# A change to a kernel

A Trainium2 kernel in raw Bass. Each change is traced through the code before it is run; then its result is given, and at the end why.

## The inputs

From the reference program:

~~~python
D_MODEL = 1024
BATCH = 1
SEQ = 256
DEPTH = 1
CHUNK = 64
EPS = 1e-6
D_CONV = D_MODEL
CONV_K = 31
SSM_EXPAND = 2
D_INNER = SSM_EXPAND * D_MODEL
SSM_HEADDIM = 64
SSM_HEADS = D_INNER // SSM_HEADDIM
SSM_GROUPS = 4
SSM_HPG = SSM_HEADS // SSM_GROUPS
SSM_STATE = 128
SSM_CONV_K = 4
N_BRANCHES = 2
IN_GLU = 2 * D_CONV
IN_Z = D_INNER
IN_XBC = D_INNER + 2 * SSM_GROUPS * SSM_STATE
IN_DT = SSM_HEADS
IN_GATE = N_BRANCHES * D_MODEL
D_IN_PROJ = IN_GLU + IN_Z + IN_XBC + IN_DT + IN_GATE
MOE_GROUPS = 8
MOE_EXPERTS_PER_GROUP = 8
N_EXPERTS = MOE_GROUPS * MOE_EXPERTS_PER_GROUP
MOE_TOP_K = 2
D_FF_EXPERT = D_MODEL // 2
MOE_BLOCK = 128
DEPTH_2 = 2
MLA_HEADS = 8
MLA_NOPE = 64
MLA_ROPE = 32
MLA_QK = MLA_NOPE + MLA_ROPE
MLA_V = 64
MLA_Q_RANK = 384
MLA_KV_RANK = 256
ROPE_BASE = 10000.0
Q_BLOCK = 128
GLA_HEADS = 4
GLA_DK = 64
GLA_DV = 128
GLA_GATE_RANK = 16
GLA_TAU = 16.0
GLA_CHUNK = 64
S5_CH = 512
S5_GROUP = 16
S5_GROUPS = S5_CH // S5_GROUP
S5_STATE = 64
def setup_inputs(seed=0):
    out = dict(first_inputs(seed))
    for name, value in second_inputs(seed + 1).items():
        if name != "x":
            out[name + "_2"] = value
    return out
def setup_inputs(seed=0):
    import zlib
    import numpy as np
    out = dict(_drawn_inputs(seed))
    spreads = {}
    factors = {'norm1_g': 7.474,
     'cv_dw_b': 8.0,
     'cv_ln_g': 8.0,
     'cv_ln_b': 8.0,
     'ssm_conv_b': 8.0,
     'd_skip': 99.575,
     'ssm_norm_g': 8.0,
     'b_grp': 8.0,
     'b_er': 7.026,
     'norm1_g_2': 2.864,
     'mla_q_norm_g_2': 8.0,
     'mla_kv_norm_g_2': 8.0,
     'mla_q_head_g_2': 8.0,
     'mla_k_head_g_2': 8.0,
     'gla_b_gate_2': 2.951,
     'gla_out_g_2': 5.898,
     's5_lam_re_2': 64.0,
     's5_lam_im_2': 16.573,
     's5_b_re_2': 31.744,
     's5_b_im_2': 31.768,
     's5_c_re_2': 32.36,
     's5_c_im_2': 32.544,
     's5_log_dt_2': 21.202,
     's5_b_glu_2': 58.622,
     'gate_b_2': 8.0,
     'norm2_g_2': 4.143}
    for name, (base, spread) in spreads.items():
        noise = np.random.default_rng([zlib.crc32(name.encode()), seed]).standard_normal(out[name].shape)
        drawn = base * np.exp(spread * noise) if base else spread * noise
        out[name] = jnp.asarray(drawn.astype(out[name].dtype))
    for name, factor in factors.items():
        out[name] = (out[name] * factor).astype(out[name].dtype)
    return out
~~~

## The kernel

This version passes the check below. Parts that the changes do not touch are left out, as marked.

~~~python
from contextlib import ExitStack
import numpy as np
import concourse.bass as bass
from concourse import mybir
F32 = mybir.dt.float32
I32 = mybir.dt.int32
U32 = mybir.dt.uint32
F32R = mybir.dt.float32r
ALU = mybir.AluOpType
ACT = mybir.ActivationFunctionType
AX = mybir.AxisListType
D = 1024
T = 256
# ... lines 14 to 17 left out
NMORE = NBLK - NEAR
# ... lines 19 to 27 left out
PAR = [("c", 8), ("bada", 48), ("n1g", 8), ("cw", 248), ("cb", 8), ("lng", 8), ("lnb", 8), ("sw", 96), ("sb", 24),
       ("dtb", 1), ("alog", 1), ("dsk", 16), ("sng", 16), ("n2g", 8), ("fg", 8)]
# ... lines 30 to 33 left out
CONST = [("ident", 128), ("ones", 128), ("amask", 128), ("lmask", 128), ("before", 128), ("iota", 256), ("upto", 64),
         ("kthr", 8), ("shift", 1), ("m64", 64), ("first", 2), ("id32", 32), ("cos", 32), ("sin", 32), ("index", 1)]
ROWS = [("brt", 72), ("qhg0", 96), ("khg0", 96), ("qhg1", 96), ("khg1", 96)]
def offsets(table):
    at, out = 0, {}
    for name, width in table:
        out[name] = (at, width)
# ... lines 41 to 46 stand in the diff
    "mm_pt": ("mm_x", 24), "mm_spread": ("mm_rt", 2), "ginv": ("tail", 24), "mm_q": ("x_turned", 8),
    "cut_high": ("fallen", 32), "cut_low": ("pos", 2), "oc_high": ("logits", 1), "oc_low": ("dst", 2),
    "mid_mean": ("neg", 2), "mid_inverse": ("dv", 2), "out_half": ("group_sum", 2), "demodulated": ("asg", 2), "ff_high": ("high", 16), "ff_low": ("low", 16), "mm_ff": ("mm_tail", 24),
# ... lines 50 to 52 left out
    "gqk": ("mod", 12), "h_mid": ("mu", 1), "h_out": ("n1_scaled", 8), "uc_sum": ("pads", 2), "head_sum": ("pads", 3), "expert_end0": ("par", 16), "expert_end1": ("x", 16), "expert_end2": ("const", 16), "hid_low": ("rest", 1), "hid_sq": ("taps", 8), "hid_sum": ("cs_parts", 1),
# ... lines 54 to 56 left out
class Line:
    def __init__(self, e, sem):
        self.e, self.sem, self.count, self.last = e, sem, {}, None
# ... lines 60 to 66 left out
    def done(self, ins, sem=None):
        sem = self.sem if sem is None else sem
        n = self.count[sem.name] = self.count.get(sem.name, 0) + 1
        ins.then_inc(sem, 1)
        self.last = (sem, n)
        return self.last
class Ring:
    def __init__(self, e, banks, named, emptied):
        self.e, self.banks, self.open, self.named, self.emptied = e, list(banks), set(), named, emptied
    def take(self, name):
        b = next(b for b in self.banks if b not in self.open)
# ... lines 78 to 87 left out
class Kernel:
    def __init__(self, nc, ctx, a, out):
# ... lines 90 to 93 left out
        self.pb = single + [self.pair[:, i, :] for i in range(2)] + [ctx.enter_context(nc.psum_tensor(f"pb{i}", [128, 512], F32)) for i in range(4, 8)]
# ... lines 95 to 98 left out
        self.par_t, self.const_t, self.rows_t = self.sb("par", [128, pn]), self.sb("const", [128, cn]), self.sb("rows", [128, rn])
        self.par = lambda name: self.par_t[:, po[name][0]:po[name][0] + po[name][1]]
# ... lines 101 to 107 left out
            self.ring = first.enter_context(nc.sbuf_tensor("ring", [128, NSLOT, 4096], F32))
            self.ar = first.enter_context(nc.sbuf_tensor("ar", [128, 93, 256], F32))
        self.raw = self.sb("raw", [128, 2, 4096], F32R)
        self.parts = self.sb("parts", [128, 4, 4096], F32R)
# ... lines 112 to 116 left out
        self.held, self.bank = {}, {}
    def sb(self, name, shape, dt=F32):
        return self.ctx.enter_context(self.nc.sbuf_tensor(name, shape, dt))
    def s(self, name):
        name = AFTER[name][0] if name in AFTER else name
        if name not in self.sems:
            self.sems[name] = self.ctx.enter_context(self.nc.semaphore(f"s_{name}"))
        return self.sems[name]
    def at(self, name, n):
        return self.s(name), AFTER[name][1] + n if name in AFTER else n
# ... lines 127 to 132 left out
    def slot(self, i, shape):
# ... lines 134 to 159 left out
        ins = e.matmul(k.pb[SUMS][:, tt:tt + 1], k.tiles(85 + g % 2, 1)[:, 0, 128 * tt:128 * tt + 128], k.con("ones")[:, 0:1],
                       start=(first and tt == 0), stop=(last and tt == 1))
# ... lines 162 to 168 left out
    at = ADDED[name]
# ... lines 170 to 175 left out
    at, sums = ADDED[name], k.tiles(89, 1)[:, 0, :]
# ... lines 177 to 185 left out
def group_square(k, o, m, x):
    if m % 4 == 0 and m >= 8:
        o.e.wait_ge(*k.at("group_summed", m // 4 - 1))
    elif m % 4 and m >= 3:
        before = m - 2 if (m - 2) % 4 else m - 3
        o.e.wait_ge(*k.at("group_added", 3 * (before // 4) + before % 4))
# ... lines 192 to 234 left out
        for _ in range(fills_at(p)):
# ... lines 236 to 252 left out
def mixer_slot(k, e, what, i, shape):
    n = LOADS.index((what, i))
    e.wait_ge(*k.at(f"slot{n % 4}", 16 * (n // 4 + 1)))
    return k.slot(n % 4, shape)
def mixer_sp(k, e):
    a, w_in = k.a, k.a["w_in"]
    e.dma_start(k.par_t[:, :], a["par"]).then_inc(k.s("par"), 16)
    e.dma_start(k.h[:, :, :], a["xT"].rearrange("(k p) n -> p k n", p=128)).then_inc(k.s("x"), 16)
    e.dma_start(k.const_t[:, :], a["const"]).then_inc(k.s("const"), 16)
    for n, (what, i) in enumerate(LOADS):
        if n >= 4:
            e.wait_ge(*mixer_used(k, *LOADS[n - 4]))
        c0 = {"ada": 512 * i, "a": 512 * i, "b": 1024 + 512 * i, "x": 4096 + 512 * i, "dt": 0, "f": 2048 + 512 * i if i < 4 else 5152 + 512 * i}[what]
        wide = 128 if what == "dt" else 512
        w = {"ada": a["w_ada"], "dt": a["w_dt"]}.get(what, w_in)
        e.dma_start(k.slot(n % 4, [128, 8, wide]), w_tile(w, 0, 8, c0, c0 + wide)).then_inc(k.s(f"slot{n % 4}"), 16)
    for n, (what, i) in enumerate(TAIL_LOADS):
        if n < 2:
            e.wait_ge(*mixer_used(k, *last_in_slot(n)))
        else:
            e.wait_ge(*k.at("low", 2 * n - 2))
# ... lines 274 to 276 left out
        e.dma_start(k.slot(n % 2, [128, 16, 256] if what == "ssm" else [128, 8, 512]), src).then_inc(k.s(f"raw{n % 2}"), 16)
    e.wait_ge(*k.at("mm_tail", 8))
    e.dma_start(k.flat(33, 576).rearrange("p (k n) -> p k n", n=72), a["w_rt"].rearrange("(k p) n -> p k n", p=128)).then_inc(k.s("w_rt"), 16)
# ... lines 280 to 306 left out
        e.matmul(p, wh, both, start=first, stop=False)
        return e.matmul(k.pb[b][:, 0:T], wl, xh, start=False, stop=False)
    e.matmul(k.pb[b][:, 0:T], wl, xh, start=False, stop=False)
    return e.matmul(p, wh, both, start=False, stop=True)
def split_parts(k, j):
    i = LOADS.index(SPLIT[j]) % 4
    low, high = (k.raw[:, i, :] if i < 2 else k.parts[:, i - 2, :]), k.parts[:, 2 + j % 2, :]
    return k.slot(i, [128, 8, 512]), low.rearrange("p (k n) -> p k n", k=8), high.rearrange("p (k n) -> p k n", k=8)
def split_high(k, o, j, half):
    raw, low, high = split_parts(k, j)
    n = LOADS.index(SPLIT[j])
    o.e.wait_ge(*k.at(f"slot{n % 4}", 16 * (n // 4 + 1)))
# ... lines 319 to 323 left out
def split_low(k, o, j, half):
    raw, low, high = split_parts(k, j)
# ... lines 326 to 331 left out
def ada_rows(k, e, ring, blk):
    w = mixer_slot(k, e, "ada", blk, [128, 8, 512])
    b = ring.take(("ada", blk))
    for i in range(4):
        for g in range(4):
            kt, c0 = 4 * (g // 2) + i, 256 * (g % 2)
# ... lines 338 to 344 left out
        ins = e.matmul(k.pb[b][:, i:4:2], k.scratch(17, 256)[:, 128 * i:128 * i + 128], k.con("first"), start=True, stop=True)
    ins.then_inc(k.s("ada_columns"), 1)
    ring.until(b, *k.at("mod", blk + 1))
def mixer_pe(k, e, emptied):
    m_ = Mix(k)
    n1, uc, xa, z = m_.n1, m_.uc, m_.xa, m_.z
    ring = Ring(e, [0, 1, 2, 3, 4, 5, 6], k.bank, emptied)
# ... lines 352 to 359 left out
    def product(name, w, c0, cols=128):
        b = ring.take(name)
        return b, k.group(e, k.pb[b][0:cols, 0:T], [(w[:, i, c0:c0 + cols], rhs[i]) for i in range(8)])
    def projection(what, blk, i):
# ... lines 364 to 373 left out
        _, wl, wh = split_parts(k, j)
# ... lines 375 to 399 left out
    b, ins = product(("dt", 0), mixer_slot(k, e, "dt", 0, [128, 8, 128]), 0)
# ... lines 401 to 412 left out
        b, ins = product(("f", n), w, 128 * (n % 4))
        ins.then_inc(k.s("mm_f"), 1)
        ring.until(b, *k.at("zg", n + 1))
    for _ in range(FIRST_FILLS):
# ... lines 417 to 420 left out
        ins = k.turn(e, k.pb[b][:, 32 * i:32 * i + 32], x, 32)
# ... lines 422 to 487 left out
        (wl, wh), (xl, xh) = w, x
# ... lines 489 to 500 left out
    for j in range(8):
        e.wait_ge(*k.at("low", 2 * j + 2))
# ... lines 503 to 508 left out
        for i in range(cols):
# ... lines 510 to 517 left out
            if n == 18:
                logits = ring.take(("logits", 0))
                e.wait_ge(*k.at("w_rt", 16))
# ... lines 521 to 532 left out
def mixer_ac(k, e, o):
    m_ = Mix(k)
    n1, uc, xa, z, g = m_.n1, m_.uc, m_.xa, m_.z, m_.g
    e.wait_ge(*k.at("par", 16))
# ... lines 537 to 586 left out
    o.done(o.after().activation(m_.ex, m_.ex, ACT.Exp, scale=-1.0))
    o.done(o.after().activation(m_.ea, k.par("alog"), ACT.Exp))
    o.done(o.after().activation(m_.ex, m_.ex, ACT.Ln, bias=1.0), k.s("ln1p"))
# ... lines 590 to 604 left out
    def decay(h):
        lbuf, bc = m_.lb[h % 6], k.pb[k.bank["cs", h // 2]][:, 256 * (h % 2):256 * (h % 2) + 256]
        c0, c1, cr = (m_.col[:, x + h:x + h + 1] for x in (64, 96, 128))
# ... lines 608 to 617 left out
    for _ in range(FIRST_FILLS):
# ... lines 619 to 626 left out
        for _ in range(fills_at(p - 1) if p else 0):
# ... lines 628 to 637 left out
    for _ in range(fills_at(PAIRS)):
# ... lines 639 to 675 left out
def tail_high(k, o, j):
    shape = tail_shape(j)
    slot, landed = tail_raw(j)
    raw, (low, high) = k.slot(slot, [128] + shape), halves(k, j, shape)
    o.e.wait_ge(*k.at(f"raw{slot}", landed))
# ... lines 681 to 691 left out
def tail_low(k, o, j):
    shape = tail_shape(j)
    raw, (low, high) = k.slot(tail_raw(j)[0], [128] + shape), halves(k, j, shape)
    s = shape[0] // 2
    for i in range(2):
        o.e.wait_ge(*k.at("high", 2 * j + i + 1))
        o.done(o.e.tensor_tensor(low[:, s * i:s * i + s, :], raw[:, s * i:s * i + s, :], high[:, s * i:s * i + s, :].bitcast(F32), ALU.subtract), k.s("low"))
def mixer_ve(k, e, o):
# ... lines 700 to 707 left out
    def ada_add(blk):
        e.wait_ge(*k.at("ada_columns", blk + 1))
        c0 = 4 * blk
        o.done(o.after().tensor_tensor(k.mod[:, c0:c0 + 4], k.pb[k.bank["mod", blk]][:, 0:4], k.par("bada")[:, c0:c0 + 4], ALU.add), k.s("mod"))
    e.wait_ge(*k.at("par", 16))
# ... lines 713 to 728 left out
        for _ in range(min(n, ready[0] - taps[0])):
# ... lines 730 to 873 left out
    for j in range(8):
# ... lines 875 to 877 left out
        if j == 7:
            e.wait_ge(*k.at("w_rt", 16))
# ... lines 880 to 911 left out
        self.at, self.f = 0, k.flat(8, 1280)
# ... lines 913 to 940 left out
ORDER = [(q, r, j) for q in range(NBLK // 4) for r in range(3) for j in range(4) if (q, j) != (DOUBLE, 1)]
# ... lines 942 to 947 left out
def matrix_home(k, n, kt):
    where, at = HOMES[n % MATRICES]
    home = k.ring[:, at, :] if where == "ring" else k.flat(at, 4096)
# ... lines 951 to 961 left out
def all_quads(k, e, quad, behind=None):
    for q in range(QUADS):
        if q == QUADS - 1:
            e.wait_ge(*k.at("table", 2))
            count = e.value_load(k.tab[0:1, NMORE:NMORE + 1], min_val=0, max_val=NMORE)
# ... lines 967 to 976 left out
def moe_sp(k, e):
    a = k.a
    held = {}
    def used(n):
        q, r, _ = ORDER[n]
# ... lines 982 to 991 left out
    def quad(q):
# ... lines 993 to 1000 left out
        for r, name in enumerate(("w1", "w3", "w2")):
            kt = 8 if r < 2 else 4
            rows = [slice(0, kt // 2), slice(kt // 2, kt)] if in_halves(q, r) else [slice(0, kt)]
            for half, part in enumerate(rows):
                for j in range(4):
# ... lines 1006 to 1016 left out
                    home = matrix_home(k, n, kt)[:, part, :]
                    landed = k.s(matrix_landed(n, half)[0])
                    if q < NEAR // 4:
                        e.dma_start(home, src).then_inc(landed, 16)
                    else:
                        e.dma_start(home, src, cond=filled[j]).then_inc(landed, 16)
    all_quads(k, e, quad)
def moe_pe(k, e, emptied):
    v = Moe(k)
    emptied[SUMS] = k.at("root", ROOT["h"] + 1)
    ring = Ring(e, [0, 1, 2, SUMS], k.bank, emptied)
# ... lines 1028 to 1031 left out
        ins = k.turn(e, k.pb[lg][:, 72 * tt:72 * tt + 72], v.rl[0:72, 128 * tt:128 * tt + 128], 72)
    ins.then_inc(k.s("logits_turned"), 1)
    ring.until(lg, *k.at("lg", 3))
    for tt in range(2):
        for half in range(2):
# ... lines 1037 to 1039 left out
            ins.then_inc(k.s("n2_turned"), 1)
# ... lines 1041 to 1050 left out
    k.group(e, k.pb[more][0:64, 0:1], [(v.asg[:, i, :], ones[:, 0:1]) for i in range(2)]).then_inc(k.s("counted"), 1)
    def count_more(step):
        p = k.pb[more]
        e.wait_ge(*k.at("blocks", step))
        if step == 1:
            e.matmul(p[0:64, 2:5], k.con("upto")[0:64, :], v.nb, start=True, stop=True)
            e.matmul(p[0:64, 5:8], ones[0:64, 0:64], v.nb, start=True, stop=True).then_inc(k.s("counted"), 1)
        elif step == 2:
            e.matmul(p[0:64, 8:9], k.con("upto")[0:64, :], v.pick[:, 0:1], start=True, stop=True)
            e.matmul(p[0:64, 9:10], ones[0:64, 0:64], v.pick[:, 1:2], start=True, stop=True).then_inc(k.s("counted"), 1)
        else:
            e.matmul(p[0:1, 10:10 + NMORE], k.con("index")[0:64, :], v.cmp, start=True, stop=True)
            e.matmul(p[:, PLACES:PLACES + 64], ones[0:64, :], v.dg, start=True, stop=True).then_inc(k.s("counted"), 1)
# ... lines 1064 to 1152 left out
def moe_ac(k, e, o):
# ... lines 1154 to 1160 left out
    for n in range(4):
        e.wait_ge(*k.at("n2_turned", n + 1))
# ... lines 1163 to 1194 left out
def moe_ve(k, e, o):
# ... lines 1196 to 1200 left out
    o.done(e.tensor_tensor(k.misc[:, 20:28], k.par("fg"), k.par("n1g0"), ALU.mult))
    o.done(e.tensor_tensor(squared_gain(k), k.par("fg"), k.par("fg"), ALU.mult))
    e.wait_ge(*k.at("root", ROOT["h"] + 1))
    o.done(e.reciprocal(v.inv, v.root), k.s("inverse"))
    both = range(2)
# ... lines 1206 to 1253 left out
    def count_more(step):
        p = k.pb[k.bank["count", 0]]
        e.wait_ge(*k.at("counted", step + 1))
# ... lines 1257 to 1261 left out
            o.done(e.tensor_scalar(v.nb[:, 2:3], v.nb[:, 0:1], 1.5, None, ALU.is_gt), k.s("blocks"))
# ... lines 1263 to 1268 left out
            o.done(o.after().tensor_tensor(v.pick[:, 1:2], v.pick[:, 0:1], v.nb[:, 0:1], ALU.mult), k.s("blocks"))
# ... lines 1270 to 1295 left out
    def quad(q):
# ... lines 1297 to 1301 left out
        row = o.done(o.after().tensor_scalar(v.row, place, 128.0 * q, None, ALU.subtract))
# ... lines 1303 to 1353 left out
    o.done(e.tensor_copy(final_norm(k), inv))
def final_norm(k):
    return k.tiles(92, 1)[:, 0, :]
# ... lines 1357 to 1361 left out
UNITS = [("cq0", (0, 512), 0, 128, "ve"), ("cq1", None, 128, 128, "ve"), ("cq2", None, 256, 128, "ac"), ("ckv0", None, 384, 128, "ac"),
         ("ckv1", (512, 928), 0, 128, "ac"), ("kpe0", None, 128, 32, "ve"), ("kpe1", None, 128, 32, "ve"), ("gq0", None, 160, 128, "ac"),
         ("gq1", None, 288, 128, "ac"),
         ("su0", (2096, 2608), 128, 128, "ac"), ("su1", None, 256, 128, "ac"), ("su2", None, 384, 128, "ac"), ("gr3", None, 0, 128, "ac"),
         ("su3", (2608, 2736), 0, 128, "ac"),
         ("gk0", (928, 1184), 0, 128, "ac"), ("gk1", None, 128, 128, "ac"),
         ("gv0", (1184, 1696), 0, 512, "ve"), ("gv1", None, 0, 512, "ve"),
         ("lr", (1696, 2096), 0, 16, "ve"), ("gr0", None, 16, 128, "ac"), ("gr1", None, 144, 128, "ac"), ("gr2", None, 272, 128, "ac")]
# ... lines 1370 to 1375 stand in the diff
    n = sum(u[4] == on for u in UNITS)
    return f"unit_{on}", l * n + sum(u[4] == on for u in UNITS[:i + 1])
# ... lines 1378 to 1380 left out
class Units:
    def __init__(self, parts, behind=0):
        self.parts, self.behind, self.asked, self.n = parts, behind, 0, 0
    def more(self, count):
        self.asked += count
        while self.n < self.asked - self.behind:
            self.n += next(self.parts)
    def settle(self):
        while self.n < self.asked:
            self.n += next(self.parts)
    def upto(self, name):
        self.asked = max(self.asked, AT[name] + 1)
        while self.n <= AT[name]:
            self.n += next(self.parts)
PHASES = [("squares", 0), ("sums", 0), ("roots", 0), ("latent", 0)]
for _t in range(2):
    PHASES += [(_p, _t) for _p in ("project", "heads", "head_roots", "rope_q", "turn_q", "rope_k", "turn_k", "keep_k")]
# ... lines 1398 to 1419 left out
    at = sum(FIRST_BRANCH[:step])
    return range(at, at + FIRST_BRANCH[step]) if step >= 0 else range(0)
class Layer:
    def __init__(self, k, l):
# ... lines 1424 to 1445 left out
        self.at = k.scratch(17, 512).rearrange("p (b n) -> p b n", b=2)
# ... lines 1447 to 1455 left out
        names = ("lr", "st", "a", "b", "kr", "r", "th", "dn", "e", "s1", "sh", "re", "im", "m2", "cr", "ci", "u", "w")
        self.p = {n: f[:, 16 * i:16 * i + 16] for i, n in enumerate(names)}
# ... lines 1458 to 1463 stand in the diff
        self.both = [both_halves(k, 56 + m if m < 24 else m - 24, 24 + m) for m in range(32)]
        self.relu, self.hsq = k.tiles(80, 2), k.tiles(82, 2)
def unit_place(v, name):
    for x in ("cq", "ckv", "gq", "gk", "gr", "su"):
        if name.startswith(x) and name[len(x):].isdigit():
            to = {"cq": v.cq, "ckv": v.ckv, "gq": v.gq, "gk": v.gk, "gr": v.gr, "su": v.su}[x]
            return to[:, int(name[len(x):]), :], ACT.Silu if x == "gr" else ACT.Copy
    return {"kpe0": v.kpe[:, 0, :], "kpe1": v.kpe[:, 1, :], "gv0": v.gv[:, 0, :], "gv1": v.gv[:, 1, :], "lr": v.lr[0:16, :]}[name], None
CUTS = [("w_br_s5_2", 0, 1, [4, 1024])]
def as_parts(k, i, shape):
    x = k.raw[:, i, :] if i < 2 else k.parts[:, i - 2, :]
    return x.rearrange("p (k n) -> p k n", k=shape[0])
def cut_high(k, o, l, b):
    name, raw, high, shape = CUTS[b]
    i, count = k.held[l, name]
    o.e.wait_ge(*k.at(f"layer_slot{i}", count))
    o.e.wait_ge(*k.at("mm_branch", 24 * l + 8))
    s = shape[0] // 2
    for half in range(2):
        o.done(o.e.activation(as_parts(k, high, shape)[:, s * half:s * half + s, :], k.slot(raw, [128] + shape)[:, s * half:s * half + s, :], ACT.Copy), k.s("cut_high"))
def cut_low(k, o, l, b):
    name, raw, high, shape = CUTS[b]
    s = shape[0] // 2
    for half in range(2):
# ... lines 1488 to 1493 stand in the diff
def ff_source(a, l, j):
    if j < 2:
# ... lines 1496 to 1500 left out
class Slots:
    def __init__(self, k, l):
        self.k, self.l, self.count = k, l, [0] * 4
        self.free = [None] * 4
    def load(self, e, name, i, shape, src, used):
        if self.free[i] is not None:
            e.wait_ge(*self.k.at(*self.free[i]))
        self.count[i] += 16
        e.dma_start(self.k.slot(i, shape), src).then_inc(self.k.s(f"layer_slot{i}"), 16)
        self.k.held[self.l, name] = (i, self.count[i])
        self.free[i] = used
def unit_done(l, i):
    return "mm_unit", l * NUNIT + i + 1
def layer_sp(k, e, l, slots):
# ... lines 1515 to 1518 left out
    def columns(name, i):
        at = AT[name]
        c0, c1 = UNITS[at][1]
        last = next((n for n in range(at + 1, NUNIT) if UNITS[n][1]), NUNIT) - 1
        slots.load(e, name, i, [128, 8, c1 - c0], w_tile(a["w_in_2"][l], 0, 8, c0, c1), unit_done(l, last))
# ... lines 1524 to 1528 left out
    columns("su0", 2)
    slots.load(e, "wq", 3, [128, 3, 768], w_tile(a["mla_w_uq_2"][l], 0, 3, 0, 768), ("mm_kv", 4 * l + 4))
    slots.load(e, "wk", 0, [128, 2, 1024], w_tile(a["mla_w_ukv_2"][l], 0, 2, 0, 1024), ("mm_kv", 4 * l + 4))
    columns("su3", 1)
# ... lines 1533 to 1544 left out
    slots.load(e, "raw", 3, [128, 8, 512], ff_source(a, l, 0), ("ff_low", 2 * (NSPLIT * l + 1)))
    branch(1, 2, ("mm_branch", 24 * l + 16))
    branch(2, 0, ("mm_branch", 24 * l + 24))
    for j in range(1, NSPLIT):
# ... lines 1549 to 1552 left out
        e.dma_start(k.slot(j % 2, [128, 8, 512]), ff_source(a, l, j)).then_inc(k.s(f"ff_raw{j % 2}"), 16)
def layer_pe(k, e, l, emptied_by):
    v = Layer(k, l)
    n = v.n
    ring, s5_ring, mla_ring = (Ring(e, banks, k.bank, emptied_by) for banks in ([0, 1], [2, 3], [5, 6, 7]))
    def landed(name, shape):
        i, count = k.held[l, name]
        e.wait_ge(*k.at(f"layer_slot{i}", count))
        return k.slot(i, shape)
    def unit_parts():
        for i, (name, cols, at, wide, on) in enumerate(UNITS):
            if cols:
                w = landed(name, [128, 8, cols[1] - cols[0]])
            b = ring.take(("unit", l, i))
            if i < NLEAD:
# ... lines 1568 to 1571 left out
                sem, count = emptied(name, l)
                ring.until(b, *k.at(sem, count))
# ... lines 1574 to 1576 left out
                yield 1
                continue
            if i == NLEAD:
# ... lines 1580 to 1585 stand in the diff
            else:
                ins = k.group(e, k.pb[b][0:wide, 0:T], [(w[:, j, at:at + wide], n[:, j, :]) for j in range(8)])
            ins.then_inc(k.s("mm_unit"), 1)
            sem, count = emptied(name, l)
            ring.until(b, *k.at(sem, count))
            yield 1
    units = Units(unit_parts())
    def project(tt, hb, what):
        ts, at = slice(128 * tt, 128 * tt + 128), 4 * l + 2 * tt + hb
        b = mla_ring.take((what, at))
        if what == "q":
            w = landed("wq", [128, 3, 768])
            k.group(e, k.pb[b][:, 0:384], [(v.cq[:, j, ts], w[:, j, 384 * hb:384 * hb + 384]) for j in range(3)]).then_inc(k.s("mm_q"), 1)
            mla_ring.until(b, *k.at("qm", at + 1))
        else:
            w = landed("wk", [128, 2, 1024])
# ... lines 1602 to 1642 left out
    def main(phase, i):
# ... lines 1644 to 1657 left out
        elif phase == "turn_q":
# ... lines 1659 to 1751 left out
        both = [s5_ring.take(("s5_in", 16 * l + 2 * u + q)) for q in range(2)]
        both = sorted(both)
# ... lines 1754 to 1784 left out
    def branch(br, m, ring):
        name, x = BRANCHES[br][0], (v.oa, v.ob, v.oc)[br]
        w, at = None if br == 2 else landed(name, [128, 4, 1024]), 24 * l + 8 * br + m
        e.wait_ge(*k.at(("oa", "ob", "oc")[br], (4 * l + 4, 2 * l + 2, l + 1)[br]))
        b = ring.take(("branch", at))
        if br == 2:
            wl, wh = (as_parts(k, s, CUTS[0][3]) for s in CUTS[0][1:3])
# ... lines 1792 to 1809 left out
    ring = wide
# ... lines 1811 to 1813 left out
    def halved_product(b, j, i, x, first, last, late=None, late_from=0):
        wl, wh = halves(k, j, [8, 512])
        c0 = 128 * i
# ... lines 1817 to 1824 left out
    for j in range(10):
        e.wait_ge(*k.at("ff_low", 2 * (NSPLIT * l + j + 1)))
        for i in range(4):
# ... lines 1828 to 1832 left out
            else:
                wl, wh = halves(k, j, [8, 512])
# ... lines 1835 to 1843 left out
    for half in range(2):
        bs = [wide.take(("ff2", 8 * l + 4 * half + i)) for i in range(4)]
        for kb in range(4):
# ... lines 1847 to 1849 left out
            wl, wh = halves(k, j, [8, 512])
# ... lines 1851 to 1868 left out
def ff_raw(k, e, l, j):
    if j == 0:
        i, count = k.held[l, "raw"]
        e.wait_ge(*k.at(f"layer_slot{i}", count))
# ... lines 1873 to 1876 left out
    raw, (low, high) = ff_raw(k, o.e, l, j), halves(k, j, [8, 512])
# ... lines 1878 to 1886 left out
def ff_low(k, o, l, j):
    raw, (low, high) = ff_raw(k, o.e, l, j), halves(k, j, [8, 512])
    for i in range(2):
        o.e.wait_ge(*k.at("ff_high", 2 * (NSPLIT * l + j) + i + 1))
        o.done(o.e.tensor_tensor(low[:, 4 * i:4 * i + 4, :], raw[:, 4 * i:4 * i + 4, :], high[:, 4 * i:4 * i + 4, :].bitcast(F32), ALU.subtract), k.s("ff_low"))
def space_steps_ac(k, e, o, l, part):
    p = Layer(k, l).p
    if part == 0:
        o.done(o.after().activation(p["st"], k.par(f"ldt{l}"), ACT.Exp), k.s("s5_step"))
# ... lines 1896 to 1900 left out
def space_steps_ve(k, e, o, l, part):
    p, li = Layer(k, l).p, k.par(f"lim{l}")
# ... lines 1903 to 1908 left out
    if part == 0:
        ts_(p["lr"], k.par(f"lre{l}"), -1e-4, None, ALU.min, ALU.bypass)
# ... lines 1911 to 1914 left out
        ts_(p["kr"], p["kr"], ROUND, None, ALU.subtract, ALU.bypass)
# ... lines 1916 to 1936 left out
    elif part == 4:
# ... lines 1938 to 1943 left out
        tt_(p["ci"], p["u"], p["w"], ALU.subtract)
        tt_(p["ci"], p["ci"], p["m2"], ALU.mult)
def layer_ac(k, e, o, l):
# ... lines 1947 to 1950 left out
    def unit_parts():
        for i, (name, cols, at, wide, on) in enumerate(UNITS):
            if on == "ac":
                e.wait_ge(*k.at("mm_unit", NUNIT * l + i + 1))
                acc = k.pb[k.bank["unit", l, i]][:, 0:T]
                if name.startswith("gate"):
# ... lines 1957 to 1962 left out
                    elif m == 23:
                        e.wait_ge(*k.at("mm_gate", l + 1))
                    o.done(e.activation(v.gate[m], acc, ACT.Sigmoid, bias=k.par(f"gateb{l}")[:, m:m + 1]), k.s("unit_ac"))
# ... lines 1966 to 1971 stand in the diff
        if phase == "squares":
            o.after()
# ... lines 1974 to 1976 left out
        elif phase == "roots":
# ... lines 1978 to 1985 left out
        elif phase in ("rope_k", "keep_k"):
            n = 0 if phase == "rope_k" else 1
            for hb in range(2):
# ... lines 1989 to 1991 left out
                o.done(e.activation((v.qt, v.kt)[n][0:96, 4 * hb:4 * hb + 4, 128 * i:128 * i + 128], p, ACT.Copy), k.s("qkt"))
# ... lines 1993 to 2030 left out
        o.done(o.after(t).activation(s, s, ACT.Sin, scale=6.283185))
        o.done(e.activation(c, c, ACT.Sin, scale=-6.283185, bias=k.quarter), k.s("waves"))
# ... lines 2033 to 2057 left out
    for m in range(4):
        o.done(e.activation(v.oc_high[:, m, :], v.oc[:, m, :], ACT.Copy), k.s("oc_high"))
    cut_high(k, o, l, 0)
    for m in range(8):
        e.wait_ge(*k.at("mg", 16 * l + 8 + m + 1))
        o.done(e.activation(v.mgh[:, m, :], v.mg[:, m, :], ACT.Copy), k.s("mg_high"))
    for j in range(NSPLIT):
# ... lines 2065 to 2072 left out
        for i in range(4):
            m = 4 * j + i
            if j < 2:
# ... lines 2076 to 2078 left out
                o.done(e.activation(v.nh[:, m, :], v.n[:, m, :], ACT.Copy), k.s("n_high"))
            elif j < 10:
# ... lines 2081 to 2084 left out
                o.done(e.activation(v.relu[:, m % 2, :], k.pb[k.bank["ff", 72 * l + 8 + m]][:, T:2 * T], ACT.Copy), k.s("relu"))
                for n in ([m - 1] if m else []) + ([31] if m == 31 else []):
                    e.wait_ge(*k.at("hid_sq", 32 * l + n + 1))
                    o.done(e.activation(v.high[n], v.hsq[:, n % 2, :], ACT.Copy), k.s("hid_high"))
            elif j in (13, 17):
# ... lines 2090 to 2093 left out
                o.done(e.activation(v.relu[:, m % 2, :], k.pb[k.bank["ff2", 8 * l + m]][:, T:2 * T], ACT.Copy), k.s("out_half"))
# ... lines 2095 to 2097 left out
                o.done(e.activation(v.gh[:, m, :], k.h[:, m, :], ACT.Identity, scale=k.par("n1g1")[:, m:m + 1]), k.s("gh"))
# ... lines 2099 to 2101 left out
    if l:
        for n in range(4):
            if n % 2 == 0:
                e.wait_ge(*k.at("turned_out", n + 1))
                o.done(o.after().activation(out_tile(k, n), k.pb[k.bank["out", n]][:, :], ACT.Copy), k.s("out_ac"))
def out_tile(k, n):
    return k.flat(4 * (n // 2), 1024)[:, 512 * (n % 2):512 * (n % 2) + 512]
def layer_ve(k, e, o, l):
# ... lines 2110 to 2113 left out
    if l == 0:
        norm = v.norm
        o.done(o.after().tensor_tensor(norm, final_norm(k), inv, ALU.mult))
    o.after()
    def unit_parts():
        for i, (name, cols, at, wide, on) in enumerate(UNITS):
            if on == "ve":
                e.wait_ge(*k.at("mm_unit", NUNIT * l + i + 1))
                to, _ = unit_place(v, name)
# ... lines 2123 to 2130 left out
    if l:
        e.wait_ge(*k.at("gh", 16))
# ... lines 2133 to 2141 stand in the diff
        o.done(o.after().reciprocal(iv, rt))
        o.done(o.after().tensor_tensor(x, x, iv.unsqueeze(2).to_broadcast([128, 8, 96]), ALU.mult))
# ... lines 2144 to 2152 left out
        o.done(o.after(t2).tensor_tensor(x1, r[0], r[1], ALU.subtract))
# ... lines 2154 to 2160 left out
    def main(phase, i):
        if phase == "latent":
# ... lines 2163 to 2168 left out
            o.after()
            for n in range(3):
# ... lines 2171 to 2176 stand in the diff
                if i:
                    e.wait_ge(*k.at("mm_turn", 8 * l + 4))
                e.wait_ge(*k.at("mm_q", at + 1))
                o.done(e.tensor_copy(v.qm[:, hs, :], k.pb[k.bank["q", at]][:, 0:384].rearrange("p (h n) -> p h n", h=4)), k.s("qm"))
                pv = k.pb[k.bank["kv", at]][:, :].rearrange("p (h n) -> p h n", h=4)
# ... lines 2182 to 2187 stand in the diff
                o.done(o.after().tensor_reduce(v.sm[:, 32 * n:32 * n + 8], v.sq, AX.X, ALU.add), k.s("head_sum"))
        elif phase == "rope_q":
            rope(i, 0, v.qm, f"qhg{l}")
# ... lines 2191 to 2212 left out
        elif phase == "prob":
# ... lines 2214 to 2218 left out
            if i == 0:
                e.wait_ge(*k.at("mm_gate", l + 1))
                b = k.pb[k.bank["gate_in", l]]
                for n in range(2):
                    o.done(e.tensor_scalar(v.bc[:, n, :], b[:, 256 * n:256 * n + 256], k.par(f"glab{l}")[:, n:n + 1], None, ALU.add), k.s("gate_in"))
        elif phase == "exp" and i == 3:
            after_unit(k, e, l, "gr2")
# ... lines 2226 to 2231 left out
        elif phase == "keep_p":
# ... lines 2233 to 2238 left out
            if i == 0:
                e.wait_ge(*k.at("gate_ln", l + 1))
                o.done(o.after().scalar_tensor_tensor(v.x, v.bc, 0.0, v.x, ALU.min, ALU.subtract))
# ... lines 2242 to 2284 left out
        elif phase == "ob":
            for n in range(2):
                hs = slice(2 * n, 2 * n + 2)
                e.wait_ge(*k.at("mm_spread", 2 * l + n + 1))
                o.done(e.scalar_tensor_tensor(v.ob[:, hs, :].rearrange("p h n -> p (h n)"), v.gr[:, hs, :].rearrange("p h n -> p (h n)"), k.par(f"gog{l}"),
                                              k.pb[k.bank["spread", 2 * l + n]][:, :], ALU.mult, ALU.mult), k.s("ob"))
    def fraction(u):
        s, c = v.sn[u % 2], v.cs[u % 2]
        e.wait_ge(*k.at("angle", 2 * (8 * l + u + 1)))
        o.done(o.after().tensor_scalar(c, s, ROUND, ROUND, ALU.add, ALU.subtract))
        o.done(o.after().tensor_tensor(s, s, c, ALU.subtract), k.s("fraction"))
    def demodulate(u):
# ... lines 2297 to 2308 left out
        o.done(o.after(t2).tensor_tensor(v.pi, v.pi, v.sy, ALU.subtract))
# ... lines 2310 to 2312 left out
        done = []
# ... lines 2314 to 2323 left out
        o.done(o.after(t2).tensor_tensor(v.sy, v.sy, c, ALU.mult), k.s("scanned"))
    def s5_y(g):
        e.wait_ge(*k.at("mm_out", 8 * l + 2 * g + 2))
# ... lines 2327 to 2333 stand in the diff
            demodulate(u)
        elif step == "scan":
            scan(u)
# ... lines 2337 to 2350 left out
    o.done(o.after(t1).scalar_tensor_tensor(v.ct[1], wide[1], -1.0, wide[2], ALU.mult, ALU.subtract), k.s("s5_c"))
    o.done(o.after(t2).tensor_tensor(v.ct[0], v.ct[0], wide[0], ALU.subtract), k.s("s5_c"))
    def branch(br, m):
        at = 24 * l + 8 * br + m
# ... lines 2355 to 2367 left out
    def mg_low(m):
        e.wait_ge(*k.at("mg_high", 8 * l + m + 1))
        o.done(e.tensor_tensor(v.mgl[:, m, :], v.mg[:, m, :], v.mgh[:, m, :].bitcast(F32), ALU.subtract), k.s("mg_low"))
    ff_low(k, o, l, 0)
    for m in range(4):
        e.wait_ge(*k.at("oc_high", 4 * l + m + 1))
        o.done(e.tensor_tensor(v.oc_low[:, m, :], v.oc[:, m, :], v.oc_high[:, m, :].bitcast(F32), ALU.subtract), k.s("oc_low"))
# ... lines 2375 to 2384 left out
    def hid_low(m):
        e.wait_ge(*k.at("hid_high", 32 * l + m + 1))
        return o.done(e.tensor_tensor(v.low[m], v.hsq[:, m % 2, :], v.high[m].bitcast(F32), ALU.subtract), k.s("hid_low"))
    def n_low(m):
        e.wait_ge(*k.at("n_high", 8 * l + m + 1))
        o.done(e.tensor_tensor(v.nl[:, m, :], v.n[:, m, :], v.nh[:, m, :].bitcast(F32), ALU.subtract), k.s("n_low"))
    low_done = [None, None]
    for j in range(NSPLIT):
# ... lines 2393 to 2405 left out
        for i in range(4):
            m = 4 * j + i
            if j < 2:
                e.wait_ge(*k.at("mm_ff", 72 * l + m + 1))
                t = o.done(e.tensor_tensor(k.h[:, m, :], k.pb[k.bank["ff", 72 * l + m]][:, 0:T], k.h[:, m, :], ALU.add), k.s("h_mid"))
                o.done(o.after(t).tensor_scalar(v.n[:, m, :], k.h[:, m, :], k.par(f"n2g{l}")[:, m:m + 1], None, ALU.mult), k.s("n_mid"))
# ... lines 2412 to 2443 left out
def layer_po(k, e, l):
# ... lines 2445 to 2448 left out
    for i, part in enumerate(("re", "im")):
        sb, sc = k.a[f"s5b_{part}{l}"], k.a[f"s5c_{part}{l}"]
        for par in range(2):
            for q in range(4):
                p0 = 32 * q + 16 * par
                e.dma_start(v.bt[i][p0:p0 + 16, :, 64 * par:64 * par + 64], sb.rearrange("(t q) i p -> q i t p", q=8)[2 * q + par]).then_inc(k.s("s5_bc"), 16)
            e.dma_start(v.ct[i][64 * par:64 * par + 64, :, 16 * par:16 * par + 16], sc.rearrange("(s g) p i -> g p s i", g=2)[par]).then_inc(k.s("s5_bc"), 16)
# ... lines 2456 to 2460 left out
def build(nc, a, out):
    with ExitStack() as ctx:
        k = Kernel(nc, ctx, a, out)
        with nc.Block() as block:
            @block.sync
            def _(e):
# ... lines 2467 to 2474 left out
            def _(e):
# ... lines 2476 to 2481 left out
            def _(e):
# ... lines 2483 to 2488 left out
            def _(e):
# ... lines 2490 to 2495 left out
            def _(e):
# ... lines 2497 to 2522 left out
    for name, (at, width) in offsets(PAR)[0].items():
        table[:cols[name].shape[0], at:at + width] = cols[name]
    line = np.zeros((1, sum(w for _, w in ROWS)), np.float32)
    for name, (at, width) in offsets(ROWS)[0].items():
# ... lines 2527 to 2563 left out
~~~

## The check

Each version is built for the chip and then run in the instruction-level simulator with its race detector on. The run must end, and the outputs must be finite and agree with the reference within bounds. A version can fail by a data race, a semaphore race, a deadlock, NaN or inf, wrong values, a read of memory that it has not written, or a refusal by the build. The simulator fills memory that was never written with NaN and refuses most reads of bytes that still belong to an earlier tile.

## Change 1, to the kernel above

~~~diff
--- before.py
+++ after.py
@@ -41,6 +41,7 @@
         at += width
     return out, at
 AFTER = {
+    "front_high": ("counted", 4), "front_low": ("blocks", 3), "unit_high": ("n2_turned", 4), "unit_low": ("w_rt", 16),
     "gss": ("hg", 9), "st": ("logits_turned", 1), "mm_state": ("place", 2),
     "mm_branch": ("ada_columns", 12), "mm_gate": ("ada_rows", 12), "mm_glu": ("cb", 4), "mm_in": ("cs_row", 16), "mm_inner": ("dt_turned", 1),
     "mm_intra": ("mean_sum", 1), "mm_ket": ("mixed", 32), "mm_kv": ("mm_a", 8), "mm_o": ("mm_b", 8), "mm_out": ("mm_dt", 1), "mm_outer": ("mm_f", 32),
@@ -1370,6 +1371,9 @@
 UNITS += [(f"gate{m}", (2736 + 128 * m, 3248 + 128 * m) if m % 4 == 0 else None, 128 * (m % 4), 128, "ac") for m in range(24)]
 AT = {u[0]: i for i, u in enumerate(UNITS)}
 NUNIT = len(UNITS)
+FRONT = ["gq0", "gq1", "su0", "su1", "su2", "gr3", "su3", "gr0", "gr1", "gr2"]
+FRONT_HOME = [0, 1, 2, 0, 1, 2, 0, 1, 0, 1]
+FRONT_BEHIND = {"ckv0": [0, 1, 2], "gq0": [3], "gq1": [4], "su0": [5], "su1": [6], "gv1": [7, 8], "gr0": [9]}
 def emptied(name, l):
     i = AT[name]
     on = UNITS[i][4]
@@ -1458,6 +1462,7 @@
         self.p["mag"], self.p["ph"] = k.misc[:, 32:48], k.misc[:, 48:64]
         self.mg, self.tmp, self.mgl, self.mgh = k.tiles(41, 8), k.tiles(28, 2), k.act[:, 60:68, :], k.act[:, 68:76, :]
         self.nh, self.nl = k.act[:, 8:16, :], k.act[:, 16:24, :]
+        self.fh, self.fl = k.act[:, 41:49, :], k.act[:, 49:57, :]
         self.oc_high, self.oc_low = k.act[:, 33:37, :], k.act[:, 16:20, :]
         self.high = [k.act[:, 24 + m, :] for m in range(32)]
         self.low = [k.act[:, (56 + m if m < 24 else m - 24), :] for m in range(32)]
@@ -1488,6 +1493,25 @@
         rows = slice(s * half, s * half + s)
         o.e.wait_ge(*k.at("cut_high", 2 * l + half + 1))
         o.done(o.e.tensor_tensor(as_parts(k, raw, shape)[:, rows, :], k.slot(raw, [128] + shape)[:, rows, :], as_parts(k, high, shape)[:, rows, :].bitcast(F32), ALU.subtract), k.s("cut_low"))
+def front_parts(k, l, s):
+    i = AT[FRONT[s]]
+    name, (c0, c1) = next(UNITS[n][0:2] for n in range(i, -1, -1) if UNITS[n][1])
+    at, (slot, count) = UNITS[i][2], k.held[l, name]
+    both = [x.rearrange("p (k n) -> p k n", k=8)[:, :, at:at + 128]
+            for x in (k.ring[:, slot, 0:8 * (c1 - c0)], (k.raw[:, slot, :] if slot < 2 else k.parts[:, slot - 2, :])[:, 0:8 * (c1 - c0)])]
+    home = FRONT_HOME[s]
+    high = k.raw[:, 0, 2048 + 1024 * home:3072 + 1024 * home] if home < 2 else k.parts[:, 1, 2304:3328]
+    return both + [high.rearrange("p (k n) -> p k n", k=8), (f"layer_slot{slot}", count)]
+def front_high(k, o, l, s):
+    raw, _, high, landed = front_parts(k, l, s)
+    o.e.wait_ge(*k.at(*landed))
+    before = [FRONT[t] for t in range(s) if FRONT_HOME[t] == FRONT_HOME[s]]
+    o.e.wait_ge(*k.at(*unit_done(l, AT[before[-1] if before else "ckv0"])))
+    o.done(o.e.activation(high, raw, ACT.Copy), k.s("unit_high"))
+def front_low(k, o, l, s):
+    raw, low, high, _ = front_parts(k, l, s)
+    o.e.wait_ge(*k.at("unit_high", len(FRONT) * l + s + 1))
+    o.done(o.e.tensor_tensor(low, raw, high.bitcast(F32), ALU.subtract), k.s("unit_low"))
 BRANCHES = (("w_br_mla_2", 0), ("w_br_gla_2", 1), ("w_br_s5_2", 2))
 NSPLIT = 18
 FF_GROUPS = [4, 8] + [8 + 4 * (i + 1) for i in range(8)] + [40 + 4 * (i + 1) for i in range(8)]
@@ -1580,6 +1604,16 @@
                 for j in range(8):
                     e.wait_ge(*k.at("n_in", 8 * l + j + 1))
                     ins = e.matmul(k.pb[b][0:wide, 0:T], w[:, j, at:at + wide], n[:, j, :], start=(j == 0), stop=(j == 7))
+            elif name in FRONT:
+                s = FRONT.index(name)
+                _, wl, wh, _ = front_parts(k, l, s)
+                e.wait_ge(*k.at("unit_low", len(FRONT) * l + s + 1))
+                for j in range(8):
+                    if s == 0:
+                        e.wait_ge(*k.at("front_low", 8 * l + j + 1))
+                    e.matmul(k.pb[b][:, 0:T], wh[:, j, :], v.fh[:, j, :], start=(j == 0), stop=False)
+                    e.matmul(k.pb[b][:, 0:T], wl[:, j, :], v.fh[:, j, :], start=False, stop=False)
+                    ins = e.matmul(k.pb[b][:, 0:T], wh[:, j, :], v.fl[:, j, :], start=False, stop=(j == 7))
             elif name[:-1] in ("kpe", "gv"):
                 ts = slice(128 * int(name[-1]), 128 * int(name[-1]) + 128)
                 ins = k.group(e, k.pb[b][:, 0:wide], [(n[:, j, ts], w[:, j, at:at + wide]) for j in range(8)])
@@ -1966,6 +2000,11 @@
                 else:
                     to, func = unit_place(v, name)
                     o.done(e.activation(to, acc, func), k.s("unit_ac"))
+                if name == "cq2":
+                    for j in range(8):
+                        o.done(e.activation(v.fh[:, j, :], v.n[:, j, :], ACT.Copy), k.s("front_high"))
+                for s in FRONT_BEHIND.get(name, ()):
+                    front_high(k, o, l, s)
             yield 1
     units = Units(unit_parts(), behind=1)
     def main(phase, i):
@@ -2133,9 +2172,10 @@
     for i in range(8):
         o.done(e.tensor_tensor(v.n[:, i, :], v.gh[:, i, :], norm, ALU.mult), k.s("n_in"))
     units.upto("cq1")
-    if l == 0:
-        for m in range(8):
-            o.done(e.scalar_tensor_tensor(k.h[:, m, :], k.h[:, m, :], k.par("fg")[:, m:m + 1], final_norm(k), ALU.mult, ALU.mult), k.s("h_final"))
+    for i in range(8):
+        e.wait_ge(*k.at("front_high", 8 * l + i + 1))
+        o.done(e.tensor_tensor(v.fl[:, i, :], v.n[:, i, :], v.fh[:, i, :].bitcast(F32), ALU.subtract), k.s("front_low"))
+    front_low(k, o, l, 0)
     def rope(tt, i, x, g):
         rt, iv = v.sm[:, 32 * i + 8:32 * i + 16], v.sm[:, 32 * i + 16:32 * i + 24]
         e.wait_ge(*k.at("head_root", 4 * l + 2 * tt + i + 1))
@@ -2171,6 +2211,13 @@
                 o.done(e.scalar_tensor_tensor(v.cq[:, n, :], v.cq[:, n, :], k.par(f"qng{l}")[:, n:n + 1], inv, ALU.mult, ALU.mult), k.s("latent"))
             for n in range(2):
                 o.done(e.scalar_tensor_tensor(v.ckv[:, n, :], v.ckv[:, n, :], k.par(f"kvg{l}")[:, n:n + 1], v.linv, ALU.mult, ALU.mult), k.s("latent"))
+            front_low(k, o, l, 6)
+        elif phase == "roots":
+            front_low(k, o, l, 5)
+        elif (phase, i) == ("turn_q", 0):
+            front_low(k, o, l, 7)
+        elif (phase, i) == ("keep_k", 0):
+            front_low(k, o, l, 8)
         elif phase == "heads":
             for hb in range(2):
                 at, hs = 4 * l + 2 * i + hb, slice(4 * hb, 4 * hb + 4)
@@ -2182,6 +2229,8 @@
                 e.wait_ge(*k.at("mm_kv", at + 1))
                 o.done(e.tensor_copy(v.km[:, hs, 0:64], pv[:, :, 0:64]))
                 o.done(e.tensor_copy(v.v[:, i, hs, :], pv[:, :, 64:128]), k.s("v"))
+            if i:
+                front_low(k, o, l, 9)
             o.done(e.tensor_copy(v.km[:, :, 64:96], v.kpe[:, i, :].unsqueeze(1).to_broadcast([128, 8, 32])))
             for n, x in enumerate((v.qm, v.km)):
                 o.done(o.after().tensor_tensor(v.sq, x, x, ALU.mult))
@@ -2327,7 +2376,14 @@
         o.done(e.scalar_tensor_tensor(v.oc[:, g, :], v.su[:, g, :], k.par(f"s5d{l}")[:, g:g + 1], k.pb[4][:, 0:T], ALU.mult, ALU.add), k.s("s5_y"))
     def space(step, u):
         if step == "make" and u == 0:
+            front_low(k, o, l, 1)
+            front_low(k, o, l, 2)
             fraction(0)
+            if l == 0:
+                for m in range(8):
+                    o.done(e.scalar_tensor_tensor(k.h[:, m, :], k.h[:, m, :], k.par("fg")[:, m:m + 1], final_norm(k), ALU.mult, ALU.mult), k.s("h_final"))
+            front_low(k, o, l, 3)
+            front_low(k, o, l, 4)
         elif step == "demod":
             if u in (2, 4, 6):
                 s5_y(u // 2 - 1)
~~~

### Trace

1. The hunks in order.
 - `AFTER`: `front_high` counts on semaphore `counted` from 4, `front_low` on `blocks` from 3, `unit_high` on `n2_turned` from 4, `unit_low` on `w_rt` from 16.
 - Tables: `FRONT` (10 units), `FRONT_HOME` (three homes), `FRONT_BEHIND` (the unit after which ScalarE issues each high part).
 - `Layer`: `fh` on act tiles 41..48, `fl` on 49..56.
 - `front_parts`, `front_high`, `front_low`: ring slot, low copy in `raw`/`parts`, high part in `raw[:,0,2048:4096]` or `parts[:,1,2304:3328]`.
 - `layer_pe`: units in `FRONT` become three matmuls per j, after `unit_low` s+1.
 - `layer_ac`: eight `fh` copies after `cq2`, then `front_high` calls from `FRONT_BEHIND`.
 - `layer_ve`: `h_final` taken out, eight `fl` subtractions, `front_low` 0.
 - `layer_ve` main: `front_low` 6, 5, 7, 8, 9 at five phases.
 - `space`: `front_low` 1, 2, `h_final`, 3, 4 at "make", u = 0.

2. Semaphore bases. `counted` gets one increment from the asg group and one from each of steps 1, 2, 3: 4 in all. `blocks` is waited for at 1, 2, 3 by TensorE, which agrees with base 3. `n2_turned` is incremented in the tt/half loop and waited for as `n + 1` with n up to 3: 4. `w_rt` gets one DMA of 16. All four bases agree with the printed code. `unit_high` number s+1 is therefore `n2_turned >= 4 + s + 1` in layer 0.

3. Would a later `o.after()` wait on too small a number? `done` counts `self.count[sem.name]` per Line from 0, and `n2_turned`, `counted` and `w_rt` were raised by others. The body of `after` is left out, so whether it adds a base cannot be read. On VectorE, rope's `o.after().reciprocal(iv, rt)` becomes the new last instruction, and the multiply waits on it, so a weak wait there would not reach the data chain. On ScalarE the "squares" phase begins with `o.after()`; what was issued last before it lies in omitted lines. This stays open as a possible race.

4. Shapes of the split matmul. `wh[:, j, :]` is 128 columns, `fh[:, j, :]` is a 256-column tile, output `pb[b][:, 0:T]`. For j = 0 the first matmul has `start=True`, the last of j = 7 has `stop=True`; 24 matmuls form one group in one bank. All operands come from SBUF and the result goes to PSUM. This closes.

5. Does the `fh`/`fl` handshake run? ScalarE makes eight increments after `cq2`; VectorE waits `front_high 8*l + i + 1` for i = 0..7 after `units.upto("cq1")`; TensorE waits `front_low 8*l + j + 1` in s = 0. `cq2` needs only `n` and its weights on TensorE, so nothing points back. Whether tiles 41..56 hold something else at that time rests on omitted lines.

6. Homes. s = 0, 3, 6, 8 share home 0; s = 1, 4, 7, 9 home 1; s = 2, 5 home 2. For s = 3, `before` is `["gq0"]` and ScalarE waits for gq0's matmuls before overwriting. For s = 0 it waits for `ckv0`'s unit, already met behind `ckv0`. Reuse of a home is guarded by `unit_done`. The slot of the `lr` group, which fixes the low copy for s = 7, 8, 9, is omitted.

7. Is each `front_high` issued once? The calls sit in `layer_ac`'s `unit_parts`, under `if on == "ac":`. That body is indented 16 spaces; the added `for s in FRONT_BEHIND.get(name, ()):` is also at 16, while `yield 1` is at 12. So the added loop runs only for units marked "ac". Keys by owner from `UNITS`:
 - `ckv0` "ac": s = 0, 1, 2.
 - `gq0` "ac": 3. `gq1` "ac": 4.
 - `su0` "ac": 5. `su1` "ac": 6.
 - `gv1`: `("gv1", None, 0, 512, "ve")`, listed for s = 7, 8.
 - `gr0` "ac": 9.
 At `gv1` the test `on == "ac"` is false and only `yield 1` runs. No other printed line calls `front_high`. So s = 7 and s = 8 are never issued.

8. What waits for them, layer 0? After s = 6, `unit_high` has 7 increments, so `n2_turned` is 4 + 7 = 11. VectorE at `(phase, i) == ("turn_q", 0)` calls `front_low(k, o, l, 7)`, whose wait is `unit_high` 8, that is `n2_turned >= 12`. The next increment could come only from s = 9, issued behind `gr0`.

9. Can s = 9 arrive first? ScalarE's `gr0` entry begins with `e.wait_ge(*k.at("mm_unit", NUNIT * l + i + 1))` for `gr0`. TensorE increments `mm_unit` for `gr0` after its matmuls, and `gr0` is in `FRONT` at s = 7: it first waits `unit_low` 8. VectorE's `unit_low` increments are one per `front_low`; those other than s = 7 issued before it number at most seven (s = 0..6), since s = 8 and s = 9 come at keep_k 0 and heads 1, later in `PHASES`. The eighth is s = 7 itself, behind `n2_turned >= 12`.

10. The cycle: VectorE waits for an eighth `unit_high`; ScalarE issues it only after `gr0`'s matmuls; TensorE issues those only after the eighth `unit_low`; VectorE issues that after its wait. Each engine's waits stand in its own program order, so no timing breaks it. Layer 1 is not reached.

11. The low-part order. The count `unit_low` s+1 is by issue order on VectorE, so s = 1..4 at "make" should precede 5 at "roots". How space steps interleave with phases is omitted. Any other order would not supply an eighth increment either.

12. The moved `h_final`. It reads `final_norm(k)` on tile 92 and rewrites `k.h` later than before. The early users of `k.h` shown are the `gh` activations for layer 1 and the `h_mid` additions, both much later. Writers of tile 92 in between are not printed.

13. Weighing. The missing high parts for `gr0` and `gr1`, keyed to a VectorE unit inside a ScalarE-only branch, stop three engines on every schedule in layer 0. The `after` base and the tile overlaps are only possible faults resting on omitted lines. The forecast is a deadlock, with `n2_turned` standing at 11 where VectorE needs 12.

Verdict before the run: it deadlocks (chance of passing: 3 in 100).

### Result

The version deadlocked.

~~~text
DeadlockException: Deadlock detected!
simulate(): machine quiescent with 57 timeline(s) still parked — deadlock:
  core 0 I-17078: parked on SemWait { wait: SyncWait { sync_type: semaphore, id: 129, ant_name: Some("s_n2_turned"), wait_mode: sem_ge_imm, wait_value: Some(12), wait_reg: None }, receive_overhead_ns: 7 }
  core 0 I-20563: parked on SemWait { wait: SyncWait { sync_type: semaphore, id: 151, ant_name: Some("s_dt"), wait_mode: sem_ge_imm, wait_value: Some(3), wait_reg: None }, receive_overhead_ns: 8 }
[cut]
~~~

## Trying a fix

Steps 7 to 10 of the trace already found this fault: `s_n2_turned` with wait value 12 is base 4 plus `unit_high` 8, the high part of `gr0` that is keyed to VectorE's `gv1`. The other printed wait, `s_dt` at 3, has no printed owner, and the rest of the list is cut.

~~~diff
--- before.py
+++ after.py
@@ -2004,6 +2004,6 @@
                     for j in range(8):
                         o.done(e.activation(v.fh[:, j, :], v.n[:, j, :], ACT.Copy), k.s("front_high"))
-                for s in FRONT_BEHIND.get(name, ()):
-                    front_high(k, o, l, s)
+            for s in FRONT_BEHIND.get(name, ()):
+                front_high(k, o, l, s)
             yield 1
     units = Units(unit_parts(), behind=1)
~~~

With the loop outside `if on == "ac":`, ScalarE issues s = 7 and 8 at `gv1`, before it waits for `gr0`. All ten high parts then come once and in order, and the other keys keep their places. The homes stay guarded by the matmuls of `su2` and `su3`. Left-out pacing may reach `gv1` too late for `turn_q` 0, the `lr` weights may land late, and a tile overlap or the weak `o.after()` may now show. Passing is somewhat more likely than not. Chance of passing: 62 in 100.

The patched version passed the check.

The run confirms that s = 7 and 8 are issued early enough for `turn_q` 0 and that no later wait stops; a chip run was not made. The forecast's doubts about pacing, the `lr` weights, tile overlap and `o.after()` were guesses at left-out lines, and none showed. The patch cures the fault: it supplies the missing increments, brings only the waits that `front_high` itself holds for s = 7 and 8, and gives up no part of the change. The other keys of `FRONT_BEHIND` are all "ac" units, so no second place needs mending.

## Why change 1 failed

The rule comes from the code: the increments that a `wait_ge` counts must come from instructions that are issued and do not depend on that wait. Before the change, `gr0` took the plain `k.group` path and needed no high or low part, so the engine filter in `layer_ac` decided only who drained a bank. A chip would stop as well; the Trainium skill's page on debugging hangs lists unsatisfiable semaphore waits as a cause (not run).

The trace in hindsight. The cause was reached; step 7 decided it, and steps 8 to 10 derive the wait that the message prints. The patched version has the same `AFTER` bases, moved `h_final` and `fh`/`fl` tiles, so the doubts of steps 3, 5, 11 and 12 did no harm in the simulator; for the chip they stay unsettled. Steps 3, 5, 6, 11 and 12 touched left-out lines and said so. The word "only" in step 5 is too strong: `cq2` is the third unit on the two banks `[0, 1]`, so it also needs a bank that VectorE empties for `cq0` or `cq1`. `units.upto("cq1")` does that before VectorE waits for `front_high`, so the conclusion of the step holds.

To carry over. When per-unit work is hung on a table of names inside a generator that filters units by engine, check each key's engine against the branch the new loop stands in, then count the increments the first later wait needs.
